# A change to a kernel

A Trainium2 kernel in raw Bass. Each change is traced through the code before it is run; then its result is given, and at the end why.

## The inputs

From the reference program:

~~~python
D_MODEL = 1024
BATCH = 1
SEQ = 512
DEPTH = 2
GRID_W = 64
CTX_LEN = 256
F32 = jnp.float32
EPS = 1e-6
NEG = -1e30
N_MOD = 9
FFN_RESIDUAL = 0.5
D_FF = 256 * math.ceil(8 * D_MODEL / 3 / 256)
HEAD_DIM = 64
A_Q_HEADS = D_MODEL // (2 * HEAD_DIM)
A_KV_HEADS = max(1, A_Q_HEADS // 4)
WINDOW = 128
BLOCK = 128
ROPE_BASE = 10000.0
R_DIM = 64
R_HEADS = D_MODEL // (2 * R_DIM)
R_CHUNK = 128
R_MIN_EXP = 5.0
A_Q_W = A_Q_HEADS * HEAD_DIM
A_KV_W = A_KV_HEADS * HEAD_DIM
R_W = R_HEADS * R_DIM
Q_WIDTHS = (A_Q_W, R_W, R_W)
KV_WIDTHS = (A_KV_W, A_KV_W, R_W, R_W)
Q_SIDE = sum(Q_WIDTHS)
IN_W = Q_SIDE + sum(KV_WIDTHS)
MIX_W = A_Q_W + R_W
HY_EMB = 33
HY_ORDER = 64
HY_SHORT = 3
HY_MAX_DECAY = math.log(1e-2) / 0.3
HY_MIN_DECAY = math.log(1e-2) / 1.5
N_EVEN = (DEPTH + 1) // 2
N_ODD = DEPTH // 2
kernel_name = 'hybrid_swa_retention_hyena_prefix_dit'
_drawn_inputs = setup_inputs
def setup_inputs(seed: int = 0) -> dict:
    key = jax.random.key(seed)
    ks = iter(jax.random.split(key, 32))
    D = D_MODEL
    def nrm(shape, s):
        return jax.random.normal(next(ks), shape, F32) * s
    expo = jnp.arange(R_HEADS, dtype=F32) + R_MIN_EXP
    decay0 = jnp.log(2.0 ** expo - 1.0)
    return {
        'x': nrm((BATCH, SEQ, D), 1.0),
        'c': nrm((BATCH, D), 1.0),
        'ctx': nrm((BATCH, CTX_LEN, D), 1.0),
        'c_ctx': nrm((D,), 1.0),
        'w_mod': nrm((DEPTH, D, N_MOD * D), 0.5 * D ** -0.5),
        'b_mod': nrm((DEPTH, N_MOD * D), 0.02),
        'norm_pre': 1.0 + nrm((DEPTH, 3, D), 0.02),
        'norm_post': 1.0 + nrm((DEPTH, 3, D), 0.02),
        'ffn_gate': nrm((DEPTH, 2, D, D_FF), D ** -0.5),
        'ffn_up': nrm((DEPTH, 2, D, D_FF), D ** -0.5),
        'ffn_down': nrm((DEPTH, 2, D_FF, D), D_FF ** -0.5),
        'mix_w_in': nrm((N_EVEN, D, IN_W), D ** -0.5),
        'attn_sink': nrm((N_EVEN, A_Q_HEADS), 0.5),
        'ret_decay': decay0 + nrm((N_EVEN, 2, R_HEADS), 0.1),
        'mix_w_out': nrm((N_EVEN, MIX_W, D), MIX_W ** -0.5),
        'hy_w_in': nrm((N_ODD, D, 3 * D), D ** -0.5),
        'hy_b_in': nrm((N_ODD, 3 * D), 0.02),
        'hy_short_w': nrm((N_ODD, HY_SHORT, 3 * D), HY_SHORT ** -0.5),
        'hy_short_b': nrm((N_ODD, 3 * D), 0.02),
        'hy_f0': nrm((N_ODD, HY_EMB, HY_ORDER), HY_EMB ** -0.5),
        'hy_fb0': nrm((N_ODD, HY_ORDER), 0.1),
        'hy_f1': nrm((N_ODD, HY_ORDER, HY_ORDER), HY_ORDER ** -0.5),
        'hy_fb1': nrm((N_ODD, HY_ORDER), 0.1),
        'hy_f2': nrm((N_ODD, HY_ORDER, HY_ORDER), HY_ORDER ** -0.5),
        'hy_fb2': nrm((N_ODD, HY_ORDER), 0.1),
        'hy_f3': nrm((N_ODD, HY_ORDER, 2 * D), 0.05 * HY_ORDER ** -0.5),
        'hy_freq': 1.0 + nrm((N_ODD, HY_ORDER), 0.02),
        'hy_bias': nrm((N_ODD, D), 1.0),
        'hy_w_out': nrm((N_ODD, D, D), D ** -0.5),
    }
def setup_inputs(seed=0):
    import zlib
    import numpy as np
    out = dict(_drawn_inputs(seed))
    spreads = {}
    factors = {'norm_pre': 3.172,
     'norm_post': 5.307,
     'attn_sink': 64.0,
     'hy_b_in': 6.024,
     'hy_short_b': 5.597,
     'hy_fb0': 4.56,
     'hy_fb1': 4.791,
     'hy_fb2': 2.941,
     'hy_freq': 8.0}
    for name, (base, spread) in spreads.items():
        noise = np.random.default_rng([zlib.crc32(name.encode()), seed]).standard_normal(out[name].shape)
        drawn = base * np.exp(spread * noise) if base else spread * noise
        out[name] = jnp.asarray(drawn.astype(out[name].dtype))
    for name, factor in factors.items():
        out[name] = (out[name] * factor).astype(out[name].dtype)
    return out
~~~

## The kernel

This version passes the check below. Parts that the changes do not touch are left out, as marked.

~~~python
from contextlib import ExitStack
import math
import numpy as np
import concourse.bass as bass
from concourse import mybir
F32 = mybir.dt.float32
F32R = mybir.dt.float32r
ALU = mybir.AluOpType
ACT = mybir.ActivationFunctionType
AX = mybir.AxisListType
P = 128
D = 1024
KT = D // P
SEQ = 512
CTX = 256
# ... lines 16 to 19 left out
HEAD = 64
# ... lines 21 to 24 left out
RING = 4
# ... lines 26 to 36 left out
AK, AV, AQ, RV, RK, RQ, RG = [12], [13], [0, 1, 2, 3], [18, 19, 20, 21], [14, 15, 16, 17], [4, 5, 6, 7], [8, 9, 10, 11]
# ... lines 38 to 72 left out
    def __init__(self, src, blocks, cols, mods=None):
        self.src, self.blocks, self.cols, self.mods = src, blocks, cols, mods
        self.first = 0
        self.layers = ()
def build(nc, io):
    stages = []
    def stage(name, src, blocks, cols, mods=None):
        s = Stage(src, blocks, cols, mods)
        s.first = stages[-1][1].first + stages[-1][1].blocks if stages else 0
        stages.append((name, s))
        return s
    ffns = []
    for which, half0 in [(0, (0, 2)), (0, None)]:
# ... lines 86 to 91 left out
    for which, (half0, half1, down0) in [(1, (None, (1, 0), None)), (2, (None, None, (1, 5)))]:
# ... lines 93 to 96 left out
    ffns[3][2].layers, ffns[3][3].layers = (0, 1), (2,)
# ... lines 98 to 106 left out
    with ExitStack() as ctx:
        def sb(name, shape, dt=F32):
            return ctx.enter_context(nc.sbuf_tensor(name, shape, dt))
        def sem(name):
            return ctx.enter_context(nc.semaphore(name))
        with ExitStack() as r:
            h_hi = r.enter_context(nc.sbuf_tensor("h_hi", [P, KT, SEQ], F32R))
            h_lo = r.enter_context(nc.sbuf_tensor("h_lo", [P, KT, SEQ], F32R))
# ... lines 115 to 122 left out
        gain_out = sb("gain_out", [P, 2, 3, 2, KT])
# ... lines 124 to 128 left out
        ident = sb("ident", [P, P])
        ones = sb("ones", [P, P])
        eps = sb("eps", [P, 1])
        prod = sb("prod", [P, 2, SEQ])
        square = sb("square", [P, 2, SEQ])
        sumsq = sb("sumsq", [P, SEQ])
        rms = sb("rms", [P, 4])
# ... lines 136 to 141 stand in the diff
        sink = sb("sink", [P, HEADS])
        ret = sb("ret", [P, 2 * HEADS])
        log_decay = sb("log_decay", [P, 2 * HEADS])
        ls = sb("ls", [P, 6, 2 * HEADS])
        stats = sb("stats", [P, 2, 8])
# ... lines 147 to 153 left out
        def rb(name, shape, dt=F32):
            return scopes[-1].enter_context(nc.sbuf_tensor(name, shape, dt))
        with region():
            cx = rb("cx", [P, KT, CTX])
# ... lines 158 to 197 left out
        with region():
# ... lines 199 to 206 left out
            with region():
                dft = rb("dft", [P, 2, 4, P])
                idft = rb("idft", [P, 4, HB])
                spectra = [rb("spectrum0", [P, 2, 4, 512]), rb("spectrum1", [P, 2, 4, 512])]
# ... lines 211 to 217 stand in the diff
        mod_landed = [sem(f"mod_landed{i}") for i in range(RING)]
        mod_used, mod_row_ready, mod_turned, mod_ready = map(
            sem, ("mod_used", "mod_row_ready", "mod_turned", "mod_ready"))
        loaded, zeroed, c_ready = sem("loaded"), sem("zeroed"), sem("c_ready")
        c_loaded, x_loaded, ctx_loaded = sem("c_loaded"), sem("x_loaded"), sem("ctx_loaded")
        square_ready, square_used = sem("square_ready"), sem("square_used")
        stat_ready, rms_ready, rinv_ready, wide_ready, rbc_ready = map(
            sem, ("stat_ready", "rms_ready", "rinv_ready", "wide_ready", "rbc_ready"))
        norm_ready, full_ready, h_hi_ready, h_ready, x_ready = map(
            sem, ("norm_ready", "full_ready", "h_hi_ready", "h_ready", "x_ready"))
        stored = sem("stored")
        side_loaded, padded, dve_step = sem("side_loaded"), sem("padded"), sem("dve_step")
# ... lines 230 to 251 left out
        def products(eng, step_sem, step, c, i, part, t0, t1, done, before):
# ... lines 253 to 270 left out
            def add(n, last=False):
# ... lines 272 to 288 left out
        def _(sp):
# ... lines 290 to 295 left out
            def run_stage(s):
                first = s.first
# ... lines 298 to 325 left out
        def _(pe):
# ... lines 327 to 329 left out
            def three(out, w, cols, hi, lo, start, stop):
                slot, c = w
                pe.matmul(out, w_hi[:, slot, c:c + P], hi, start=start, stop=False)
                pe.matmul(out, w_hi[:, slot, c:c + P], lo, start=False, stop=False)
                return pe.matmul(out, w_lo[:, slot, c:c + P], hi, start=False, stop=stop)
            def mod_units(g, ks):
                for k in ks:
                    pe.wait_ge(mod_landed[k % RING], 16 * (2 * g + k // RING + 1))
                    for j in range(4):
                        ins = pe.matmul(psum[32 * j:32 * j + 32, MODP, 0:256], c_silu[:, k, :],
                                        mod_raw[:, k % RING, 256 * j:256 * j + 256],
                                        start=(k == 0), stop=(k == 7), tile_position=(0, 32 * j))
                    ins.then_inc(mod_used, 1)
            def mod_turn(g):
                pe.wait_ge(mod_row_ready, g + 1)
                for half in range(2):
                    ins = pe.transpose(psum[:, MODT, half * P:half * P + P], mod_row[:, half * P:half * P + P], ident[:, :])
                ins.then_inc(mod_turned, 1)
            def hidden(layer):
# ... lines 349 to 351 left out
                else:
                    pe.wait_ge(hid_ready, layer)
                for c in range(2):
                    lhs = f0[:, :] if layer == 0 else f12[:, layer - 1, :]
                    rhs = pos[:, c * 512:c * 512 + 512] if layer == 0 else hid[0:HID, 0, c * 512:c * 512 + 512]
                    ins = pe.matmul(psum[0:HID, 6 + c, :], lhs, rhs, start=True, stop=True)
                ins.then_inc(hid_sum, 1)
            def gate_up(s, T):
# ... lines 360 to 373 stand in the diff
                        if s.mods:
                            mod_units(g0 + i, ((0, 1, 2), (3, 4, 5), (6, 7), ())[j])
                    if s.mods:
                        mod_turn(g0 + i)
# ... lines 378 to 382 left out
            def down(s, T, tiles):
                b0, p0, g0, f0 = s.first, at["p"], at["group"], at["f"] - tiles
                per = tiles // 2
                def step(i, last):
                    for dd in range(2):
                        bank = DOWN_BANK[dd]
                        if dd or not isinstance(i, int) or i:
                            pe.wait_ge(result_read, BANKS + p0 + 2 * i + dd - 1)
                        for half in range(2):
                            j = 2 * dd + half
                            slot = (b0 + j) % RING
                            pe.wait_ge(lo_split, RING + b0 + 4 * i + j + 1)
                            for t in range(per):
                                f = half * per + t
                                if dd == 0 and (f == 0 or f == tiles - 1):
                                    pe.wait_ge(act_ready, f0 + (tiles - 1 if f == 0 else tiles))
                                ins = three(psum[:, bank, 0:T], (slot, t * P), P, act_hi[:, f, 0:T], act_lo[:, f, 0:T],
                                            f == 0, f == tiles - 1)
                            ins.then_inc(block_done, 1)
                            if s.mods:
                                mod_units(g0 + i, ((0, 1, 2), (3, 4, 5), (6, 7), ())[j])
                    if s.mods:
                        mod_turn(g0 + i)
                stepped(pe, s.blocks // 4, step, s.layers, hidden)
# ... lines 407 to 421 stand in the diff
                ins.then_inc(rbc_ready, 1)
                at["norm"] += 1
                if fill:
                    mod_turn(at["group"])
# ... lines 426 to 454 stand in the diff
                    nonlocal rotated, values
                    if tile in ROTATED:
# ... lines 457 to 459 left out
                        pe.matmul(psum[:, 4 + rotated % 2, :], rot[:, :], full[:, rotated % 2, :],
                                  start=True, stop=True).then_inc(rot_ready, 1)
                        rotated += 1
                    if tile in VALUES:
# ... lines 464 to 466 left out
                        for t in range(KEY_TILES):
                            src = sumsq[:, t * P:t * P + P] if t < 4 else prod[:, 1, (t - 4) * P:(t - 3) * P]
# ... lines 469 to 471 left out
                for n, tile in enumerate(ORDER):
                    b = mix_in.first + n
                    pe.wait_ge(lo_split, RING + b + 1)
                    for T, hi, lo in ((SEQ, h_hi, h_lo), (CTX, hc_hi, hc_lo))[:2 if tile in WITH_CTX else 1]:
                        pe.wait_ge(result_read, at["p"] + 1)
                        for k in range(KT):
                            if n == 0:
                                pe.wait_ge(h_ready, at["h"] - (KT if T == SEQ else 2 * KT) + k + 1)
# ... lines 480 to 482 left out
                    ins.then_inc(block_done, 1)
# ... lines 484 to 486 left out
            def attention_retention():
# ... lines 488 to 536 left out
                def sums(t):
                    pe.wait_ge(osq_ready, t + 1)
                    pe.matmul(psum[:, ring_bank(), :], head_ones[:, :], full[:, 0, :], start=True, stop=True).then_inc(osum_ready, 1)
# ... lines 540 to 554 left out
            def project(s, ready):
                for d in range(s.blocks):
                    b = s.first + d
                    pe.wait_ge(lo_split, RING + b + 1)
                    pe.wait_ge(result_read, at["p"] + 1)
                    for k in range(KT):
                        if d == 0:
                            ready(k)
                        ins = three(psum[:, at["p"] % 4, :], (b % RING, k * P), P, h_hi[:, k, :], h_lo[:, k, :],
                                    k == 0, k == KT - 1)
                    ins.then_inc(block_done, 1)
                    at["p"] += 1
# ... lines 567 to 573 stand in the diff
                pe.wait_ge(side_loaded, 16 * 11)
                pe.wait_ge(padded, 4)
                pe.wait_ge(result_read, at["p"] + BANKS)
                pe.wait_ge(hid_ready, 3)
                for c in range(2):
# ... lines 579 to 585 left out
                    for a in range(4):
# ... lines 587 to 589 left out
                            pe.wait_ge(piece_ready, n)
                        for m in range(4):
                            for k in range(2):
# ... lines 593 to 599 stand in the diff
                    if d >= 2:
                        pe.wait_ge(u_ready, d - 1)
                    for t in range(4):
                        ins = pe.transpose(psum[:, 6 + d % 2, t * P:t * P + P], u_t[:, d, t * P:t * P + P], ident[:, :])
                    ins.then_inc(u_turned, 1)
                for n in range(24):
                    b = hy_in.first + n
                    pe.wait_ge(lo_split, RING + b + 1)
                    pe.wait_ge(result_read, at["p"] + 1)
                    for k in range(KT):
                        if n == 0:
                            pe.wait_ge(h_ready, at["h"] - KT + k + 1)
                        ins = three(psum[:, at["p"] % 4, :], (b % RING, k * P), P, h_hi[:, k, :], h_lo[:, k, :],
                                    k == 0, k == KT - 1)
                    ins.then_inc(block_done, 1)
# ... lines 615 to 620 left out
                pe.wait_ge(result_read, at["p"] + BANKS)
# ... lines 622 to 640 left out
                                ins = pe.matmul(psum[:, 4 + n % 2, i * HB:i * HB + HB], y_f[c][:, i, m, t * P:t * P + P], idft[:, m, :],
                                                start=(m == 0), stop=(m == 3))
                        ins.then_inc(back_ready, 1)
# ... lines 644 to 650 stand in the diff
            at = {"p": 0, "f": 0, "norm": 0, "xr": 0, "pre": 0}
            def split_hi(b0, i, cols):
                slot = b0 % RING
                act.wait_ge(raw_landed[slot], 16 * (i + b0 // RING + 1))
                act.wait_ge(block_done, b0 + 4 * i + 1)
                act.activation(w_hi[:, slot, 0:cols], raw[:, slot, 0:cols], ACT.Copy).then_inc(hi_split, 1)
            def ahead(s, i, rel, last):
# ... lines 658 to 661 left out
            def hidden(layer):
                act.wait_ge(hid_arg, layer + 1)
                act.activation(hid[0:HID, 0, :], hid_t[:, :], ACT.Sin).then_inc(hid_ready, 1)
            def gate_up(s, T):
                b0, p0, f0 = s.first, at["p"], at["f"]
                def step(i, last):
                    for j in range(2):
                        ahead(s, i, 2 * j + 2, last)
                        ahead(s, i, 2 * j + 3, last)
                        bank = (p0 + 2 * j) % 4
                        act.wait_ge(block_done, RING + b0 + 4 * i + 2 * j + 1)
                        act.activation(silu[:, j, 0:T], psum[:, bank, 0:T], ACT.Silu).then_inc(silu_ready, 1)
                        act.wait_ge(result_read, BANKS + p0 + 4 * i + 2 * j + 2)
                        act.activation(act_hi[:, bass.ds(2 * i + j, 1), 0:T], prod[:, j:j + 1, 0:T],
                                       ACT.Copy).then_inc(act_hi_ready, 1)
# ... lines 677 to 688 stand in the diff
                            act.activation(square[:, dd:dd + 1, 0:T], y[:, bass.ds(2 * i + dd, 1), 0:T],
                                           ACT.Square).then_inc(square_ready, 1)
                stepped(act, s.blocks // 4, step, s.layers, hidden)
# ... lines 692 to 697 left out
            def square_x(src, T, base, piece_at=()):
                n0 = KT * at["norm"]
                for d in range(KT):
                    if base is not None:
                        act.wait_ge(x_ready, base + d + 1)
                    if n0 + d >= 2:
                        act.wait_ge(square_used, n0 + d - 1)
# ... lines 705 to 713 stand in the diff
            def adaln_in(T, layer, i, who, hi):
                c0 = KT * at["pre"]
                for d in range(KT):
                    act.wait_ge(norm_ready, c0 + d + 1)
                    if d >= 2:
                        act.wait_ge(h_ready, c0 + d - 1)
                    act.activation(full[:, d % 2, 0:T], prod[:, d % 2, 0:T], ACT.Identity,
                                   bias=mod[:, layer, 3 * i, who, d:d + 1],
                                   scale=gain_in[:, layer, i, who, d:d + 1]).then_inc(full_ready, 1)
                    act.wait_ge(full_ready, c0 + d + 1)
                    act.activation(hi[:, d, 0:T], full[:, d % 2, 0:T], ACT.Copy).then_inc(h_hi_ready, 1)
                at["pre"] += 1
            def ffn(ss, T, layer, i, who, src, chain):
                if ss not in ffns[0:2]:
                    norm(T)
                if ss is not ffns[1]:
# ... lines 730 to 736 stand in the diff
                norm(T)
                if ss is ffns[0]:
                    adaln_in(CTX, 0, 0, 1, h_hi)
                if chain:
                    square_x(src, T, at["xr"], (3, 7) if ss is ffns[3] else ())
                at["xr"] += KT
            act.dma_start(cx[:], io["ctx"]).then_inc(ctx_loaded, 16)
            for dst, src in ((ident, "ident"), (b_mod, "b_mod"), (g_pre, "g_pre"), (g_post, "g_post"), (rot, "rot"),
                             (head_ones, "head_ones"), (sign, "sign"), (sink, "sink"), (ret, "ret")):
                act.dma_start(dst[:], io[src]).then_inc(loaded, 16)
# ... lines 747 to 759 left out
            act.wait_ge(square_used, KT * (at["norm"] + 1))
# ... lines 761 to 764 left out
            def mixer_in():
# ... lines 766 to 770 left out
                def turned():
                    nonlocal values
                    act.wait_ge(v_turned, values + 1)
                    dst = av if values == 0 else rv[:, :, (values - 1) * P:values * P]
# ... lines 775 to 797 left out
            def attention_retention():
# ... lines 799 to 827 left out
                def squares(t):
# ... lines 829 to 832 left out
                    act.activation(full[:, 0, :], psum[:, 7, :], ACT.Square).then_inc(osq_ready, 1)
# ... lines 834 to 837 left out
                def ret_out(t):
                    act.wait_ge(oval_ready, t + 1)
                    act.activation(h_hi[:, 4 + t, :], full[:, 0, :], ACT.Copy).then_inc(ret_hi_ready, 1)
# ... lines 841 to 843 left out
                for s in range(MIX_STEPS):
# ... lines 845 to 857 left out
                        t = PAIR_END.index(s - 1)
                        root(t, 5 + (min(ITEMS, items_of(s).stop) + t) % 2)
                    if s - INVERTED - 2 in PAIR_END:
# ... lines 861 to 866 stand in the diff
                    act.wait_ge(square_used, n0 + d - 1)
                    act.activation(square[:, d % 2, :], y[:, d, :], ACT.Square).then_inc(square_ready, 1)
                at["p"] += KT
# ... lines 870 to 880 left out
            def hyena():
# ... lines 882 to 889 left out
                for n in range(24):
# ... lines 891 to 904 left out
                    dst = x0[:, d, :] if kind == 2 else short[:, kind, :]
# ... lines 906 to 933 left out
        def _(dve):
# ... lines 935 to 954 left out
            def mod_finish(g, layer, v):
                dve.wait_ge(mod_turned, g + 1)
                turned = psum[:, MODT, 0:256].rearrange("p (h j c) -> p c j h", h=2, j=4)
                for who in range(2):
                    dst = mod[:, layer, bass.ds(v, 1), who, :].rearrange("p o (j h) -> p (o j) h", h=2)
# ... lines 960 to 1008 left out
            def gate_up(s, T):
                b0, p0, f0, g0 = s.first, at["p"], at["f"], at["group"]
                def step(i, last):
                    for j in range(2):
# ... lines 1013 to 1017 left out
                        dve.wait_ge(block_done, RING + b0 + 4 * i + 2 * j + 2)
                        dve.wait_ge(silu_ready, f0 + 2 * i + j + 1)
                        ins = dve.tensor_tensor(prod[:, j, 0:T], psum[:, bank, 0:T], silu[:, j, 0:T], ALU.mult)
                        ins.then_inc(result_read, 2)
                        dve.wait_ge(act_hi_ready, f0 + 2 * i + j + 1)
                        dve.wait_ge(result_read, BANKS + p0 + 4 * i + 2 * j + 2)
# ... lines 1024 to 1026 left out
                    if s.mods:
                        mod_finish(g0 + i, s.mods[0], s.mods[1] + i)
                stepped(dve, s.blocks // 4, step, s.layers, hidden)
                at["p"] += s.blocks
                at["f"] += s.blocks // 2
                if s.mods:
# ... lines 1033 to 1039 stand in the diff
                dve.tensor_tensor(sumsq[:, 0:T], sumsq[:, 0:T], square[:, d % 2, 0:T], ALU.add).then_inc(square_used, 1)
            def down(s, T, final):
                b0, p0, g0, n0 = s.first, at["p"], at["group"], KT * at["norm"]
                if final:
                    dve.memset(sumsq[:, 0:T], 0.0).then_inc(zeroed, 1)
                    at["z"] = at["z"] + 1
                    dve.wait_ge(zeroed, at["z"])
                def step(i, last):
                    for dd in range(2):
# ... lines 1049 to 1052 left out
                        bank = DOWN_BANK[dd]
                        dve.wait_ge(block_done, RING + b0 + 4 * i + 2 * dd + 2)
                        dst = y[:, bass.ds(2 * i + dd, 1), 0:T]
                        src = psum[:, bank:bank + 1, 0:T]
                        if not final:
                            dve.tensor_copy(dst, src).then_inc(result_read, 1)
                        else:
# ... lines 1060 to 1065 stand in the diff
                                              ALU.add).then_inc(square_used, 1)
                    if s.mods:
                        mod_finish(g0 + i, s.mods[0], s.mods[1] + i)
                stepped(dve, s.blocks // 4, step, s.layers, hidden)
                at["p"] += s.blocks // 2
                if s.mods:
                    at["group"] += s.blocks // 4
            def norm(T):
                n = at["norm"]
                nt = T // P
# ... lines 1076 to 1084 stand in the diff
                c0 = KT * at["pre"]
                if rinv_all is None:
                    rinv_all = psum[:, RBC, 0:T]
                for d in range(KT + 1):
                    if d < KT:
                        dve.tensor_tensor(prod[:, d % 2, 0:T], src[:, d, 0:T], rinv_all, ALU.mult).then_inc(norm_ready, 1)
                    if d >= 1:
                        e = d - 1
                        dve.wait_ge(h_hi_ready, c0 + e + 1)
# ... lines 1094 to 1114 stand in the diff
                    dve.wait_ge(dve_step, at["step"])
                if ss not in ffns[0:2]:
                    norm(T)
                if ss is not ffns[1]:
                    adaln_in(src, T, h_hi, h_lo)
                gate_up(ss[0], T)
                if ss is ffns[1]:
                    norm(SEQ)
                    seq(dve.tensor_copy(kept_rinv[:, :], psum[:, RBC, :]))
                down(ss[1], T, False)
                gate_up(ss[2], T)
                down(ss[3], T, True)
                norm(T)
                if ss is ffns[0]:
                    dve.wait_ge(act_ready, at["f"])
                    adaln_in(cx, CTX, h_hi, h_lo, kept_rinv[:, 0:CTX])
                    mod_copy(at["group"])
                if ss is ffns[3]:
                    make_taps(0)
# ... lines 1134 to 1140 stand in the diff
            def seq(ins):
# ... lines 1142 to 1164 stand in the diff
            def log_sigmoid():
                n = 2 * HEADS
                seq(dve.tensor_scalar(ls[:, 2, :], ret[:, :], -1.0, None, ALU.mult))
                dve.tensor_tensor(ls[:, 0, :], ret[:, :], ls[:, 2, :], ALU.max).then_inc(ls_in, 1)
                dve.wait_ge(ls_exp, 1)
                seq(dve.tensor_scalar(ls[:, 2, :], ls[:, 1, :], 2.0, None, ALU.add))
# ... lines 1171 to 1180 left out
            def mixer_in():
                gain_pre(0, 1)
                at["step"] += 1
                dve.wait_ge(dve_step, at["step"])
# ... lines 1185 to 1190 left out
                def rotate(bank, tile):
# ... lines 1192 to 1200 left out
                    if tile in AQ or tile in RK:
                        dst = aq[:, tile, :] if tile in AQ else rk[:, tile - RK[0], 0:SEQ]
# ... lines 1203 to 1207 left out
                    else:
                        for g in range(2):
                            for half in range(2):
                                src, dst = slice(HEAD * g, HEAD * g + HEAD), slice(HEAD * half, HEAD * half + HEAD)
# ... lines 1212 to 1214 left out
                for n, tile in enumerate(ORDER):
# ... lines 1216 to 1234 left out
                    elif tile in WITH_CTX:
# ... lines 1236 to 1238 left out
                        else:
                            for g in range(2):
                                for half in range(2):
                                    src, dst = slice(HEAD * g, HEAD * g + HEAD), slice(HEAD * half, HEAD * half + HEAD)
# ... lines 1243 to 1251 left out
            def attention_retention():
                dve.wait_ge(side_loaded, 64)
                def take(u):
                    h, n, lo, hi, w = window(u)
                    own, m, i = w - CTX, (lo - n + 1) * P, u % 2
# ... lines 1257 to 1297 left out
                def finish(t):
                    dve.wait_ge(dve_step, at["step"])
                    seq(dve.tensor_tensor(prod[:, 0, :], prod[:, 0, :], full[:, 0, :], ALU.mult))
                    dve.tensor_tensor(full[:, 0, :], prod[:, 0, :], silu_g[:, t, :], ALU.mult).then_inc(oval_ready, 1)
# ... lines 1302 to 1324 left out
            def project(s):
                n0, b0 = KT * at["norm"], s.first
                seq(dve.memset(sumsq[:, :], 0.0))
                for d in range(KT):
                    split_ahead(b0 + d)
# ... lines 1330 to 1335 stand in the diff
            def mixer_post(layer):
                norm(SEQ)
# ... lines 1338 to 1350 stand in the diff
                dve.wait_ge(dve_step, at["step"])
                norm(SEQ)
                for d in range(3):
                    dve.wait_ge(filt_stored[d], 32)
                adaln_in(x, SEQ, h_hi, h_lo)
                for n in range(24):
# ... lines 1357 to 1361 left out
                    dst = x0[:, d, :] if kind == 2 else short[:, kind, :]
                    dve.wait_ge(mid_ready, n + 1)
                    dve.scalar_tensor_tensor(dst, zp[:, n % 2, 0:SEQ], hy_cols[:, 1, col:col + 1], dst, ALU.mult, ALU.add).then_inc(result_read, 1)
                    at["p"] += 1
                    dve.wait_ge(result_read, BANKS + at["p"])
                    dve.scalar_tensor_tensor(dst, zp[:, n % 2, 2:SEQ + 2], hy_cols[:, 3, col:col + 1], dst, ALU.mult, ALU.add).then_inc(conv_done, 1)
                    if kind == 1:
                        dve.wait_ge(conv_done, n + 1)
                        dve.tensor_tensor(u_t[:, d, :], short[:, 0, :], short[:, 1, :], ALU.mult).then_inc(u_t_ready, 1)
                def gate(n):
# ... lines 1372 to 1376 left out
                    dve.tensor_tensor(u_t[:, n, :], square[:, n % 2, :], x0[:, n, :], ALU.mult).then_inc(g_ready, 1)
                def split_g(tiles):
                    for d in tiles:
                        dve.wait_ge(g_hi_ready, d + 1)
                        dve.tensor_tensor(h_lo[:, d, :], u_t[:, d, :], h_hi[:, d, :].bitcast(F32), ALU.subtract).then_inc(g_split, 1)
# ... lines 1382 to 1397 left out
            make_taps(1)
            make_filter(1)
# ... lines 1400 to 1406 stand in the diff
                with pool.Fori(0, NMOD) as v:
                    for k in range(KT):
                        pool.wait_ge(mod_used, KT * (NMOD * layer + v) + k + 1)
                        pool.dma_start(mod_raw[:, k % RING, :], io["w_mod"][layer, v, k]).then_inc(mod_landed[k % RING], 16)
            load_mods(0)
            pool.wait_ge(x_ready, 16)
# ... lines 1413 to 1417 left out
            pool.wait_ge(block_done, RING + mix_in.first + ORDER.index(RK[-1]) + 1)
            pool.dma_start(mask[:], io["mask"]).then_inc(side_loaded, 16)
            pool.dma_start(dist[:], io["dist"]).then_inc(side_loaded, 16)
            for h in range(HEADS):
                pool.wait_ge(decay_exp, h + 1)
                pool.tensor_tensor(decay[:, ZERO:ZERO + P], decay[:, ZERO:ZERO + P], ident[:, :], ALU.add).then_inc(table_ready, 1)
# ... lines 1424 to 1429 left out
            pool.wait_ge(x_ready, 24)
            load_mods(1)
            pool.wait_ge(mod_used, RING + 2 * NMOD * KT)
            for dst, src in ((pos[:], io["pos"]), (f0[:], io["hy_f0"]), (f12[:, 0, :], io["hy_f1"]), (f12[:, 1, :], io["hy_f2"]),
                             (fb[:], io["hy_fb"])):
                pool.dma_start(dst, src).then_inc(side_loaded, 16)
# ... lines 1436 to 1511 left out
    at = np.abs(lag)
# ... lines 1513 to 1531 left out
def tiles(w):
# ... lines 1533 to 1582 left out
~~~

## The check

Each version is built for the chip and then run in the instruction-level simulator with its race detector on. The run must end, and the outputs must be finite and agree with the reference within bounds. A version can fail by a data race, a semaphore race, a deadlock, NaN or inf, wrong values, a read of memory that it has not written, or a refusal by the build. The simulator fills memory that was never written with NaN and refuses most reads of bytes that still belong to an earlier tile.

## Change 1, to the kernel above

~~~diff
--- before.py
+++ after.py
@@ -136,6 +136,7 @@
         rinv = sb("rinv", [P, 4])
         full = sb("full", [P, 2, SEQ])
         rinv_wide = full[:, 0, :].rearrange("p (t c) -> p t c", t=4)
+        warm = sb("warm", [P, 1])
         rot = sb("rot", [P, P])
         head_ones = sb("head_ones", [P, P])
         sign = sb("sign", [P, 2])
@@ -211,7 +212,7 @@
                 u_f = [spectra[0], raw[:].rearrange("p b (m c) -> p (b m) c", c=512).rearrange("p (j m) c -> p j m c", j=2)]
                 y_f = [spectra[1], spectra[0]]
         psum = ctx.enter_context(nc.psum_tensor("psum", [P, 8, 512], F32))
-        DOWN_BANK, STAT, RBC, MODP, MODT = (4, 3), 5, 5, 6, 7
+        DOWN_BANK, STAT, RBC, MODP, MODT = (4, 3), 4, 5, 6, 7
         raw_landed = [sem(f"raw_landed{i}") for i in range(RING)]
         hi_split, lo_split, block_done, result_read = map(sem, ("hi_split", "lo_split", "block_done", "result_read"))
         silu_ready, act_hi_ready, act_ready = map(sem, ("silu_ready", "act_hi_ready", "act_ready"))
@@ -360,14 +361,26 @@
                 b0, p0, g0 = s.first, at["p"], at["group"]
                 h0 = at["h"]
                 def step(i, last):
-                    for j in range(4):
+                    paired = not last and isinstance(i, int)
+                    if paired:
+                        for j in range(2):
+                            pe.wait_ge(lo_split, RING + b0 + j + 1)
+                            pe.wait_ge(result_read, p0 + j + 1)
+                        for k in range(KT):
+                            pe.wait_ge(h_ready, h0 - KT + k + 1)
+                            for j in range(2):
+                                ins = three(psum[:, (p0 + j) % 4, 0:T], ((b0 + j) % RING, k * P), P, h_hi[:, k, 0:T], h_lo[:, k, 0:T],
+                                            k == 0, k == KT - 1)
+                                if k == KT - 1:
+                                    ins.then_inc(block_done, 1)
+                        if s.mods:
+                            mod_units(g0, range(6))
+                    for j in range(2 if paired else 0, 4):
                         pe.wait_ge(lo_split, RING + b0 + 4 * i + j + 1)
                         pe.wait_ge(result_read, p0 + 4 * i + j + 1)
                         bank = (p0 + j) % 4
                         slot = (b0 + j) % RING
                         for k in range(KT):
-                            if j == 0:
-                                pe.wait_ge(h_ready, h0 - KT + k + 1)
                             ins = three(psum[:, bank, 0:T], (slot, k * P), P, h_hi[:, k, 0:T], h_lo[:, k, 0:T],
                                         k == 0, k == KT - 1)
                         ins.then_inc(block_done, 1)
@@ -407,15 +420,25 @@
                 at["p"] += s.blocks // 2
                 if s.mods:
                     at["group"] += s.blocks // 4
-            def norm(T, fill=False):
+            def stat(src, T, first, last):
+                for t in range(T // P):
+                    ins = pe.matmul(psum[:, STAT, t:t + 1], src[:, t * P:t * P + P], ones[:, 0:1], start=first and t == 0,
+                                    stop=last and t == T // P - 1)
+                return ins
+            def norm(T, own, fill=()):
                 n = at["norm"]
                 nt = T // P
-                pe.wait_ge(square_used, KT * (n + 1))
-                for t in range(nt):
-                    ins = pe.matmul(psum[:, STAT, t:t + 1], sumsq[:, t * P:t * P + P], ones[:, 0:1], start=True, stop=True)
-                ins.then_inc(stat_ready, 1)
+                added = KT - own
+                if added:
+                    pe.wait_ge(square_used, KT * n + added)
+                    ins = stat(sumsq, T, True, not own)
+                    if not own:
+                        ins.then_inc(stat_ready, 1)
+                for d in range(added, KT):
+                    pe.wait_ge(square_ready, KT * n + d + 1)
+                    stat(square[:, d % 2, :], T, d == 0, d == KT - 1).then_inc(square_used, 1)
                 if fill:
-                    mod_units(at["group"], list(range(8)))
+                    mod_units(at["group"], fill)
                 pe.wait_ge(wide_ready, n + 1)
                 for t in range(nt):
                     ins = pe.matmul(psum[:, RBC, t * P:t * P + P], rinv_wide[:, t, :], ident[:, :], start=True, stop=True)
@@ -426,29 +449,28 @@
                     at["group"] += 1
             def ffn(ss, T):
                 if ss not in ffns[0:2]:
-                    norm(T)
+                    norm(T, KT)
                 at["h"] += KT
                 gate_up(ss[0], T)
                 if ss is ffns[1]:
-                    norm(SEQ)
+                    norm(SEQ, 0)
                 down(ss[1], T, HALF_TILES[0])
                 gate_up(ss[2], T)
                 down(ss[3], T, HALF_TILES[1])
-                norm(T, fill=ss is ffns[0])
+                norm(T, 1, range(8) if ss is ffns[0] else ())
             pe.wait_ge(zeroed, 3)
             pe.wait_ge(c_ready, 1)
             mod_units(0, list(range(8)))
             pe.wait_ge(loaded, 16 * LOADS)
-            norm(CTX)
+            norm(CTX, 1)
             mod_turn(0)
-            mod_units(1, list(range(8)))
-            norm(SEQ)
-            mod_turn(1)
-            at["group"] += 2
+            at["group"] = 1
+            mod_units(1, range(4))
+            norm(SEQ, 1, range(4, 8))
             ffn(ffns[0], SEQ)
             ffn(ffns[1], CTX)
             def mixer_in():
-                norm(CTX)
+                norm(CTX, KT)
                 at["h"] += 2 * KT
                 rotated = values = 0
                 def after(tile):
@@ -567,7 +589,7 @@
             mixer_in()
             attention_retention()
             project(mix_out, lambda k: pe.wait_ge(att_out_ready, k + 1) if k < 4 else pe.wait_ge(ret_out_ready, k - 3))
-            norm(SEQ)
+            norm(SEQ, 1)
             ffn(ffns[2], SEQ)
             ffn(ffns[3], SEQ)
             def make_filter():
@@ -593,7 +615,7 @@
                                 ins = pe.matmul(psum[:, m, :], dft_f[:, k, m, :], taps[:, 2 * a + k, :], start=(k == 0), stop=(k == 1))
                         ins.then_inc(piece_sum, 1)
             def hyena():
-                norm(SEQ)
+                norm(SEQ, 1)
                 at["h"] += KT
                 def turn(d):
                     pe.wait_ge(u_t_ready, d + 1)
@@ -644,7 +666,7 @@
             make_filter()
             hyena()
             project(hy_out, lambda k: pe.wait_ge(g_split, k + 1))
-            norm(SEQ)
+            norm(SEQ, 1)
             ffn(ffns[4], SEQ)
         @block.scalar
         def _(act):
@@ -677,12 +699,16 @@
                 stepped(act, s.blocks // 4, step, s.layers, hidden)
                 at["p"] += s.blocks
                 at["f"] += s.blocks // 2
+            def warm_root():
+                act.activation(warm[:, :], eps[:, :], ACT.Sqrt)
             def down(s, T, final):
                 n0, p0 = KT * at["norm"], at["p"]
                 def step(i, last):
                     for dd in range(2):
                         ahead(s, i, 2 * dd + 2, last)
                         ahead(s, i, 2 * dd + 3, last)
+                        if final and last and dd == 0:
+                            warm_root()
                         if final:
                             act.wait_ge(result_read, BANKS + p0 + 2 * i + dd + 1)
                             act.wait_ge(square_used, n0 + 2 * i + dd - 1)
@@ -705,9 +731,12 @@
                     act.activation(square[:, d % 2, 0:T], src[:, d, 0:T], ACT.Square).then_inc(square_ready, 1)
                     if d in piece_at:
                         copy_piece(piece_at.index(d))
-            def norm(T):
+            def norm(T, added=False):
                 n = at["norm"]
-                act.wait_ge(stat_ready, n + 1)
+                if added:
+                    act.wait_ge(stat_ready, 1)
+                else:
+                    act.wait_ge(square_used, KT * (n + 1))
                 act.activation(rms[:, 0:T // P], psum[:, STAT, 0:T // P], ACT.Sqrt, bias=eps[:, 0:1],
                                scale=1.0 / D).then_inc(rms_ready, 1)
                 at["norm"] += 1
@@ -730,7 +759,7 @@
                     adaln_in(T, layer, i, who, h_hi)
                 gate_up(ss[0], T)
                 if ss is ffns[1]:
-                    norm(SEQ)
+                    norm(SEQ, True)
                 down(ss[1], T, False)
                 gate_up(ss[2], T)
                 down(ss[3], T, True)
@@ -861,6 +890,7 @@
                         ret_out(PAIR_END.index(s - INVERTED - 2))
             def project(s):
                 n0, p0 = KT * at["norm"], at["p"]
+                warm_root()
                 for d in range(KT):
                     split_ahead(s.first + d)
                     act.wait_ge(result_read, BANKS + p0 + d + 1)
@@ -1033,7 +1063,7 @@
                     at["group"] += s.blocks // 4
             def add_square(n, T, d):
                 dve.wait_ge(square_ready, n + 1)
-                if d is not None and d == 0:
+                if d == 0:
                     dve.tensor_copy(sumsq[:, 0:T], square[:, 0, 0:T]).then_inc(square_used, 1)
                     return
                 dve.wait_ge(square_used, n)
@@ -1060,6 +1090,8 @@
                             ins = dve.tensor_tensor(dst, src, dst, ALU.add)
                             ins.then_inc(result_read, 1)
                             n = n0 + 2 * i + dd
+                            if last and dd:
+                                continue
                             dve.wait_ge(square_ready, n + 1)
                             dve.wait_ge(square_used, n)
                             dve.tensor_tensor(sumsq[:, 0:T], sumsq[:, 0:T], square[:, dd, 0:T],
@@ -1076,9 +1108,7 @@
                 dve.wait_ge(rms_ready, n + 1)
                 dve.reciprocal(rinv[:, 0:nt], rms[:, 0:nt]).then_inc(rinv_ready, 1)
                 dve.wait_ge(rinv_ready, n + 1)
-                for t in range(nt):
-                    ins = dve.tensor_scalar(rinv_wide[:, t, :], ones[:, :], rinv[:, t:t + 1], None, ALU.mult)
-                ins.then_inc(wide_ready, 1)
+                dve.tensor_copy(rinv_wide[:, 0:nt, :], rinv[:, 0:nt].unsqueeze(2).to_broadcast([P, nt, P])).then_inc(wide_ready, 1)
                 dve.wait_ge(rbc_ready, n + 1)
                 at["norm"] += 1
             def adaln_in(src, T, hi, lo, rinv_all=None):
@@ -1094,21 +1124,27 @@
                         dve.tensor_tensor(lo[:, e, 0:T], full[:, e % 2, 0:T], hi[:, e, 0:T].bitcast(F32),
                                           ALU.subtract).then_inc(h_ready, 1)
                 at["pre"] += 1
-            def adaln_out(dst, T, layer, i, who, chain):
-                n0 = KT * at["norm"]
+            def adaln_out(dst, T, layer, i, who, add):
+                n0, s0, xr = KT * at["norm"], at["step"], at["xr"]
+                hold = [full[:, 0, 0:T], full[:, 1, 0:T], prod[:, 0, 0:T]]
                 for d in range(KT + 1):
                     if d < KT:
-                        dve.tensor_tensor(full[:, d % 2, 0:T], y[:, d, 0:T], psum[:, RBC, 0:T],
-                                          ALU.mult).then_inc(dve_step, 1)
-                        at["step"] += 1
-                        dve.wait_ge(dve_step, at["step"])
-                        dve.scalar_tensor_tensor(dst[:, d, 0:T], full[:, d % 2, 0:T],
-                                                 gain_out[:, layer, i, who, d:d + 1], dst[:, d, 0:T],
+                        if d >= 3:
+                            dve.wait_ge(x_ready, xr + d - 2)
+                        dve.tensor_tensor(hold[d % 3], y[:, d, 0:T], psum[:, RBC, 0:T], ALU.mult).then_inc(dve_step, 1)
+                    if d:
+                        e = d - 1
+                        dve.wait_ge(dve_step, s0 + e + 1)
+                        dve.scalar_tensor_tensor(dst[:, e, 0:T], hold[e % 3],
+                                                 gain_out[:, layer, i, who, e:e + 1], dst[:, e, 0:T],
                                                  ALU.mult, ALU.add).then_inc(x_ready, 1)
-                    if d >= 1 and chain:
-                        add_square(n0 + d - 1, T, d - 1)
+                        if 1 <= e <= add:
+                            add_square(n0 + e - 1, T, e - 1)
+                if add == KT:
+                    add_square(n0 + KT - 1, T, KT - 1)
+                at["step"] += KT
                 at["xr"] += KT
-            def ffn(ss, T, layer, i, who, src, chain):
+            def ffn(ss, T, layer, i, who, src):
                 if ss is not ffns[1]:
                     gain_pre(layer, i)
                     at["step"] += 1
@@ -1134,7 +1170,7 @@
                 gain_post(layer, i, 0.5)
                 at["step"] += 1
                 dve.wait_ge(dve_step, at["step"])
-                adaln_out(src, T, layer, i, who, chain)
+                adaln_out(src, T, layer, i, who, KT if ss is ffns[0] else KT - 1 if ss is ffns[3] else 0)
                 if ss is ffns[0]:
                     mod_finish(at["group"], 0, 8)
                     at["group"] += 1
@@ -1142,23 +1178,23 @@
                 ins.then_inc(dve_step, 1)
                 at["step"] += 1
                 dve.wait_ge(dve_step, at["step"])
-            for d in range(KT):
+            for d in range(KT - 1):
                 add_square(d, CTX, d)
             norm(CTX)
             seq(dve.tensor_copy(kept_rinv[:, 0:CTX], psum[:, RBC, 0:CTX]))
             mod_copy(0)
-            for d in range(KT):
+            for d in range(KT - 1):
                 add_square(KT + d, SEQ, d)
             dve.wait_ge(loaded, 16 * LOADS)
             mod_finish(0, 0, 0)
+            norm(SEQ)
             mod_copy(1)
-            norm(SEQ)
             mod_finish(1, 0, 1)
             at["group"] += 2
             for b in range(2):
                 split_lo(b, 0, 1024)
-            ffn(ffns[0], SEQ, 0, 0, 0, x, True)
-            ffn(ffns[1], CTX, 0, 0, 1, cx, True)
+            ffn(ffns[0], SEQ, 0, 0, 0, x)
+            ffn(ffns[1], CTX, 0, 0, 1, cx)
             def split_ahead(b):
                 if b + 2 < total_blocks:
                     split_lo(b + 2, 0, cols_of(b + 2))
@@ -1330,6 +1366,8 @@
                     dve.wait_ge(block_done, RING + b0 + d + 1)
                     dve.tensor_copy(y[:, d, :], psum[:, at["p"] % 4, :]).then_inc(result_read, 1)
                     at["p"] += 1
+                    if d == KT - 1:
+                        continue
                     dve.wait_ge(square_ready, n0 + d + 1)
                     dve.wait_ge(square_used, n0 + d)
                     dve.tensor_tensor(sumsq[:, :], sumsq[:, :], square[:, d % 2, :], ALU.add).then_inc(square_used, 1)
@@ -1338,13 +1376,13 @@
                 gain_post(layer, 1, 1.0)
                 at["step"] += 1
                 dve.wait_ge(dve_step, at["step"])
-                adaln_out(x, SEQ, layer, 1, 0, True)
+                adaln_out(x, SEQ, layer, 1, 0, 0)
             mixer_in()
             attention_retention()
             project(mix_out)
             mixer_post(0)
-            ffn(ffns[2], SEQ, 0, 2, 0, x, True)
-            ffn(ffns[3], SEQ, 1, 0, 0, x, True)
+            ffn(ffns[2], SEQ, 0, 2, 0, x)
+            ffn(ffns[3], SEQ, 1, 0, 0, x)
             def hyena():
                 gain_pre(1, 1)
                 at["step"] += 1
@@ -1400,7 +1438,7 @@
             hyena()
             project(hy_out)
             mixer_post(1)
-            ffn(ffns[4], SEQ, 1, 2, 0, x, False)
+            ffn(ffns[4], SEQ, 1, 2, 0, x)
         @block.gpsimd
         def _(pool):
             def load_mods(layer):
~~~

### Trace

1. Hunks in order.
- SBUF: new `warm` [P,1].
- PSUM: `STAT` moves from bank 5 to bank 4. `RBC` stays 5 and `DOWN_BANK` stays (4, 3).
- PE `gate_up`: blocks j=0,1 of an int, non-last step run interleaved over k.
- PE `norm(T, own, fill)`: `own` squares go straight into STAT and increment `square_used`; `stat_ready` only when own=0.
- PE start: group 1 units are split 4+4 around the second norm.
- PE callers: own values 0, 1 or KT.
- ACT: `warm_root`; `norm` waits on `square_used`, or on `stat_ready` when `added`.
- DVE: `add_square` test; `down` and `project` skip the last add; `norm` broadcasts with one copy.
- DVE `adaln_out`: three hold buffers and an `add` count. At the start, 7 adds per norm and `mod_copy(1)` after `norm(SEQ)`.

2. `warm`: `act.activation(warm[:, :], eps[:, :], ACT.Sqrt)` writes 4 bytes per partition that nothing reads. `eps` is already a bias of the earlier norms on ACT. Growth is tiny and no total can be formed.

3. Bank 4 during the norm after a final `down`. With own=1, PE waits `square_used >= KT*n+7`. The seventh increment is DVE's add for i=3, dd=0, after DVE's bank 4 read for that step in the same FIFO queue. The remaining tile, dd=1, sits in bank 3. So the sumsq matmuls meet no reader in bank 4. Then d=7 waits `square_ready >= KT*n+8` and reads `square[:, 1, :]`, which ACT wrote for dd=1. Consistent.

4. Written bits. `stat` sets start only at `first and t == 0`. Per the Trainium skill's PSUM page, that clears the bits of the whole 2 KiB bank over the quadrants written (here all four). Column 0 is set; t=1..3 find clear bits and overwrite; later d accumulate. With own=KT, `d == 0` starts; with own=1, sumsq starts and d=7 only adds. No other group opens in bank 4 before ACT reads it: `fill` uses bank 6 and the broadcast uses bank 5.

5. ACT's read. PE's last `square_used` rides on the t=nt-1 matmul of d=7, bringing the count to KT*(n+1), which ACT awaits. PE's next bank 4 write comes after `wide_ready`, which follows `rinv_ready` and `rms_ready`. In `ffns[1]`, `norm(SEQ, 0)` is the only incrementer of `stat_ready`, and ACT waits for 1 exactly there. Ordered.

6. Counts of `square_used` per norm; each must total 8.
- Initial CTX and SEQ: DVE 7, PE 1.
- `ffns[0]` tail: 7+1. Its `adaln_out` add=KT: e=1..7 gives squares 0..6, then one more, 8; `ffns[1]` mid norm own=0.
- `ffns[1]` tail 7+1; add=0, `mixer_in` own=KT, PE 8.
- `mix_out` project 7+1; add 0; `ffns[2]` head KT. `ffns[2]` add 0; `ffns[3]` head KT.
- `ffns[3]` add=7: squares 0..6; `hyena` own=1.
- `hy_out` 7+1; `ffns[4]` head KT.
All balance. PE and DVE increments within one norm are ordered by PE's wait on added. The next norm's increments follow `wide_ready` or `rbc_ready`, so no wait can be met by a stray one.

7. Does ACT hang on `square_x`? d=7 waits `square_used >= n0+6`. With PE consuming, d=5 gives n0+6; with DVE, add 5 happens at e=6, which needs only square 5. No cycle.

8. PE reading early with own=KT: may it hit bank 4 readers? Every square follows `x_ready`, which follows DVE's earlier queue, and ACT's own earlier queue. DVE meanwhile reads bank 5 in `adaln_out`, now a different bank from STAT. That is the collision the move avoids. For `hyena` own=1, `make_filter` stands between; its output banks at 579 to 585 are left out, so bank 4 there, and any use of `square` in the interval, is undecided.

9. `adaln_out` run. d=0: mult to `full[:,0]`, step s0+1. d=1: mult to `full[:,1]`, wait s0+1, fused op 0. d=2: `prod[:,0]`. d=3 waits `x_ready >= xr+1`, fused op 0 done, so `full[:,0]` is free. d=7 waits xr+5, op 4 done, which used hold[1]; 7%3=1. d=8 finishes op 7 after s0+8, and step advances by 8. In an ffn, `adaln_in`'s ACT readers of `prod[:,0]` and `full` finish before `h_hi_ready`, which `adaln_in` awaited. `gate_up`'s `prod` readers finish before `down` completes. PE's read of `rinv_wide` ends at `rbc_ready`. Clean.

10. Broadcast copy: `rinv_wide[:, 0:nt, :]` is [P, nt, 128] and the source has step 0 in its last dim; `rinv_ready` is awaited and `wide_ready` is on the copy itself.

11. Start-up. PE: norm(CTX), `mod_turn(0)`, group=1, units 0..3, norm with units 4..7, rbc, `mod_turn(1)` waiting `mod_row_ready >= 2`. DVE: `norm(SEQ)` returns at `rbc_ready`, then `mod_copy(1)`. No cycle. `mod_finish(0, 0, 0)` reads bank 7 before `mod_copy(1)` can release the next transpose. Group ends at 2 on both engines.

12. Paired blocks. For i=0 the waits `RING + b0 + j + 1` and `p0 + j + 1` equal the old ones. Blocks b0 and b0+1 are split by the preceding stage (first by `split_lo(b, 0, 1024)`), so waiting for both early needs nothing from this stage. Banks p0%4 and the next hold separate groups. `block_done` comes j=0 then j=1, and units 0..5 then (6,7) match the old total.

13. Is a nonzero int i with last False possible? Then the waits would lack 4*i. `stepped` is left out, and `ffns[3][2].layers` is (0, 1), so an unrolled extra step cannot be excluded. `not last and isinstance(i, int)` fits a peeled first step and last step around a loop. No printed line shows otherwise.

14. Weighing: every count, bank and buffer on the printed lines closes. The riskiest access is PE's STAT accumulation in bank 4 beside `down`, closed by `pe.wait_ge(square_used, KT * n + added)`. What remains is the unseen `stepped` (a data race if it peels more steps) and `make_filter`. The forecast is a pass.

Verdict before the run: it passes the check (chance of passing: 77 in 100).

### Result

The version passed the check. It also gave the right result on a Trainium2 chip.

## Why change 1 passed

A near version failed with a data race:

~~~text
RaceCondition: Single-core race (core 0)
WRITE(full) without proper synchronization with prior op READ(full) which is DVE instruction #234, but this WRITE is only synchronized with DVE instructions through #232.
Prior Instruction I-15085 : DVE TensorScalarPtr wait:S[dve_step]>=4 out=[dt.float32@x_set:[[4096, 128], [1, 512]]] in=[dt.float32@full_set:[[1024, 128], [1, 512]], dt.float32@gain_out_set:[[96, 128], [1, 1]], dt.float32@x_set:[[4096, 128], [1, 512]]] op0=AluOpType.mult reverse0=False op1=AluOpType.add reverse1=False apply_transpose=False is_tensor_scalar_addr=False is_scalar_tensor_tensor=True is_tensor_tensor_scan=False negate_second_output=False  update:S[x_ready]++1
[cut]
~~~

From that version to this one (the hunks that bear on the fault; 9 others are left out):

~~~diff
--- before.py
+++ after.py
@@ -1123,17 +1126,21 @@
                 at["pre"] += 1
             def adaln_out(dst, T, layer, i, who, add):
-                n0, s0 = KT * at["norm"], at["step"]
+                n0, s0, xr = KT * at["norm"], at["step"], at["xr"]
+                hold = [full[:, 0, 0:T], full[:, 1, 0:T], prod[:, 0, 0:T]]
                 for d in range(KT + 1):
                     if d < KT:
-                        dve.tensor_tensor(full[:, d % 2, 0:T], y[:, d, 0:T], psum[:, RBC, 0:T],
-                                          ALU.mult).then_inc(dve_step, 1)
+                        if d >= 3:
+                            dve.wait_ge(x_ready, xr + d - 2)
+                        dve.tensor_tensor(hold[d % 3], y[:, d, 0:T], psum[:, RBC, 0:T], ALU.mult).then_inc(dve_step, 1)
                     if d:
                         e = d - 1
                         dve.wait_ge(dve_step, s0 + e + 1)
-                        dve.scalar_tensor_tensor(dst[:, e, 0:T], full[:, e % 2, 0:T],
+                        dve.scalar_tensor_tensor(dst[:, e, 0:T], hold[e % 3],
                                                  gain_out[:, layer, i, who, e:e + 1], dst[:, e, 0:T],
                                                  ALU.mult, ALU.add).then_inc(x_ready, 1)
-                        if add and e:
+                        if 1 <= e <= add:
                             add_square(n0 + e - 1, T, e - 1)
+                if add == KT:
+                    add_square(n0 + KT - 1, T, KT - 1)
                 at["step"] += KT
                 at["xr"] += KT
~~~

The tightest place is the reuse of the hold buffers in `adaln_out`. The loop now issues the multiply for d before the fused op for d-1, so a multiply can overwrite a buffer that an earlier fused op still reads. Two lines keep it right: `hold = [full[:, 0, 0:T], full[:, 1, 0:T], prod[:, 0, 0:T]]`, and, for d >= 3, `dve.wait_ge(x_ready, xr + d - 2)`. At d=3 the multiply writes `hold[0]`, and the wait for xr+1 means fused op 0, its last reader, has completed. At d=7 it waits for xr+5, fused op 4, the last reader of `hold[1]`.

The near version wrote `full[:, d % 2, 0:T]` with no wait on `x_ready`. Its wait `s0 + e + 1` counts only multiplies, and at each rewrite it does not yet cover the fused op that last read the buffer. The message fits: a write of `full` was ordered only through DVE instruction #232, while #234, a scalar_tensor_tensor reading `full` and incrementing `x_ready`, was still unordered. The writing instruction is not named. If #232, #233 and #234 are multiply 0, multiply 1 and fused op 0, which fits their spacing, it is the multiply for d=2, on the next trip, which writes the buffer that fused op 0 reads.

The rule comes from the message: the checker does not take DVE queue order as ordering a later write after an earlier read. The Trainium skill's VectorE page reports stale same-engine reads after writes without a semaphore; it measures no write after read.

The trace in hindsight. The forecast was right. Step 9 decided it: it ran the buffer reuse with the `x_ready` counts, and xr+1 at d=3 and xr+5 at d=7 recount correctly.

Step 3 holds. PE waits on the increment of the add, and the add follows the bank 4 read by more than queue order: it waits on `square_ready`, and ACT squares that tile only after `act.wait_ge(result_read, BANKS + p0 + 2 * i + dd + 1)`.

Step 8's doubt about `make_filter` and step 13's about `stepped` rested on left-out lines; the pass settles both for this run. Step 6's totals of 8 per norm recount correctly.

To carry over. When a change lets a VectorE producer run ahead of the consumer of a rotating buffer, check that each rewrite is ordered after that buffer's last reader, by a wait that covers it or an explicit drain, not only after the producer's own earlier write of the buffer.
